# A change to a kernel

A Trainium2 kernel in raw Bass. Each change is traced through the code before it is run; then its result is given, and at the end why.

## The inputs

From the reference program:

~~~python
D_MODEL = 1024
BATCH = 1
SEQ = 1024
DEPTH = 1
DEC_BATCH = 8
DEC_SEQ = 8
PAST_LEN = 1024
PAGE_SIZE = 128
MIX_WIDTH = D_MODEL
LRU_WIDTH = MIX_WIDTH // 2
LRU_BLOCKS = 8
LRU_BLOCK = LRU_WIDTH // LRU_BLOCKS
CONV_WIDTH = 4
LRU_C = 8.0
ATTN_HEADS = 8
HEAD_DIM = (MIX_WIDTH - LRU_WIDTH) // ATTN_HEADS
KV_HEADS = 2
GROUP = ATTN_HEADS // KV_HEADS
WINDOW = 128
ROPE_THETA = 10000.0
N_MEM = 256
X_HEADS = 4
X_HEAD_DIM = D_MODEL // X_HEADS
D_FF = 2816
EPS = 1e-6
Q_WIDTH = ATTN_HEADS * HEAD_DIM
KV_WIDTH = KV_HEADS * HEAD_DIM
IN_COLS = 2 * LRU_WIDTH + Q_WIDTH + 2 * KV_WIDTH
kernel_name = 'hymba_rglru_swa_macaron_memxattn_step'
~~~

The reference program's inputs, by name, type and shape:

~~~text
x_prompt: float32 [1, 1024, 1024]
x_sample: float32 [8, 8, 1024]
mem_prompt: float32 [1, 256, 1024]
cache_mem_k: float32 [1, 8, 256, 4, 256]
cache_mem_v: float32 [1, 8, 256, 4, 256]
cache_swa_k: float32 [1, 8, 128, 2, 64]
cache_swa_v: float32 [1, 8, 128, 2, 64]
state_conv: float32 [1, 8, 3, 512]
state_lru_h: float32 [1, 8, 512]
g_ffn1: float32 [1, 1024]
w1_gate: float32 [1, 1024, 2816]
w1_up: float32 [1, 1024, 2816]
w1_down: float32 [1, 2816, 1024]
g_mix: float32 [1, 1024]
w_in: float32 [1, 1024, 1792]
conv_w: float32 [1, 4, 512]
conv_b: float32 [1, 512]
w_a: float32 [1, 8, 64, 64]
b_a: float32 [1, 512]
w_i: float32 [1, 8, 64, 64]
b_i: float32 [1, 512]
lam: float32 [1, 512]
sink: float32 [1, 8]
g_lru_out: float32 [1, 512]
g_attn_out: float32 [1, 512]
w_out: float32 [1, 1024, 1024]
g_xattn: float32 [1, 1024]
g_mem: float32 [1, 1024]
w_cq: float32 [1, 1024, 1024]
w_ck: float32 [1, 1024, 1024]
w_cv: float32 [1, 1024, 1024]
w_co: float32 [1, 1024, 1024]
g_ffn2: float32 [1, 1024]
w2_gate: float32 [1, 1024, 2816]
w2_up: float32 [1, 1024, 2816]
w2_down: float32 [1, 2816, 1024]
g_final: float32 [1024]
~~~

## The kernel

This version passes the check below. Parts that the changes do not touch are left out, as marked.

~~~python
from contextlib import ExitStack
import numpy as np
import concourse.bass as bass
from concourse import mybir
F32 = mybir.dt.float32
F32R = mybir.dt.float32r
ALU = mybir.AluOpType
ACT = mybir.ActivationFunctionType
AX_X = mybir.AxisListType.X
P = 128
D = 1024
KT = D // P
SEQ = 1024
NS, LS = 8, 8
TS = NS * LS
T = TS + SEQ
# ... lines 17 to 23 left out
WIN = 128
NB = SEQ // WIN
KVH = 2
GRP = NH // KVH
NM = 256
# ... lines 29 to 31 left out
IN_T = (2 * LRU + NH * HD + 2 * KVH * HD) // P
NEG = -1.0e30
CH = [(0, 364), (364, 362), (726, 362)]
NC = len(CH)
M_U, M_G, M_Q, M_K, M_V = 0, 4, 8, 12, 13
DOWN_BANKS = (6, 7, 0, 3, 1, 4, 2, 5)
COLS = {}
_n = 0
for _name, _w in [("g_ffn1", KT), ("g_mix", KT), ("g_xattn", KT), ("g_ffn2", KT), ("g_mem", KT), ("g_final", KT),
                  ("g_lru_out", LT), ("g_attn_out", LT), ("conv_w", 4 * LT), ("conv_b", LT), ("b_a", LT),
                  ("b_i", LT), ("lam", LT), ("sink", NH), ("sink_s", 4), ("h0", LT * NS), ("hist", LT * NS * 3)]:
    COLS[_name] = (_n, _w)
    _n += _w
NCST = _n
# ... lines 46 to 52 stand in the diff
SUM0 = {k: sum(1 if j == "mem" else NC for j in NORMS[:n]) for n, k in enumerate(NORMS)}
SPLIT0 = {k: n * NC * KT for n, k in enumerate(("ffn1", "mix", "cat", "xattn", "co", "ffn2"))}
def groups_before(pair):
    return max(base + (min(pair, b) - a) * each for a, b, base, each in GROUPS if pair > a) if pair else 0
class Steps:
    def __init__(self, eng, sem, base=0):
        self.eng, self.sem, self.base, self.n = eng, sem, base, 0
    def mark(self, ins):
        self.n += 1
        ins.then_inc(self.sem, 1)
        return self.base + self.n
    def done(self, ins):
        self.eng.wait_ge(self.sem, self.mark(ins))
def build(nc, t_in, t_out):
    ctx = ExitStack()
    with ctx:
        def sem(name):
            return ctx.enter_context(nc.semaphore(name))
        START = 16512
        LIMIT = 229344
        def at(name, shape, off, dt=F32):
            size = 4 * int(np.prod(shape[1:]))
            assert off % 32 == 0 and off + size <= LIMIT, (name, off, size)
            return nc.alloc_sbuf_tensor_at(name, shape, dt, offset=off)
        ROW = 4 * T
        X0 = START
        A0 = X0 + KT * ROW
        RS0 = A0 + 2 * KT * ROW
        W0 = RS0 + ROW
        C0 = W0 + 6 * 4096
        P0 = C0 + 928 + 512 + 576
        x = at("x", [P, KT, T], X0)
        act_hi = at("act_hi", [P, KT, T], A0, F32R)
        act_lo = at("act_lo", [P, KT, T], A0 + KT * ROW, F32R)
        rstd = at("rstd", [P, T], RS0)
# ... lines 88 to 93 stand in the diff
        small = at("small", [P, NSM], C0 + 1440)
        ACC0 = P0 + 68608
        lrup = at("lrup", [P, 8, LT], ACC0 + 2 * ROW)
        acc = at("acc", [P, T], ACC0)
        sq = at("sq", [P, T], ACC0 + ROW)
        ff_raw_up = at("ff_raw_up", [P, KT, P], P0)
        ff_raw_down = at("ff_raw_down", [P, KT, P], P0 + 4096)
# ... lines 101 to 108 left out
        mix = at("mix", [P, IN_T, T], P0)
# ... lines 110 to 112 left out
        bd = at("bd", [P, LT, 2, P], P0 + M_V * ROW)
        mem_kT = at("mem_kT", [P, KT, NM], P0 + M_G * ROW)
        mem_v = at("mem_v", [P, 2, D], P0 + M_G * ROW + 8192)
        mem_raw = at("mem_raw", [P, KT, NM], P0 + M_G * ROW + 8192)
        cur = [A0]
        def here(name, shape, dt=F32):
            tns = at(name, shape, cur[0], dt)
            cur[0] += -(-4 * int(np.prod(shape[1:])) // 32) * 32
            assert cur[0] <= RS0, name
            return tns
        rope_cos = here("rope_cos", [P, T])
        rope_sin = here("rope_sin", [P, T])
        masks = here("masks", [P, 2, 2 * WIN])
# ... lines 126 to 131 left out
        v_b = here("v_b", [P, WIN])
        v_n = [here(f"v_n{s}", [P, KVH * HD]) for s in range(2)]
        rot_q = here("rot_q", [P, GRP, WIN])
        rot_k = here("rot_k", [P, WIN])
        st8 = here("st8", [P, 8, NH])
        memn_hi = here("memn_hi", [P, KT, NM], F32R)
        memn_lo = here("memn_lo", [P, KT, NM], F32R)
# ... lines 139 to 163 left out
        ps = ctx.enter_context(nc.psum_tensor("ps", [P, 8, 512], F32))
# ... lines 165 to 167 left out
        def cd(name, j):
            return cst[:, bass.ds(j + COLS[name][0], 1)]
# ... lines 170 to 186 left out
        w_split = [sem(f"w_split{s}") for s in range(2)]
        w_mm = [sem(f"w_mm{s}") for s in range(2)]
# ... lines 189 to 203 left out
        lru_normed = sem("lru_normed")
        swa_tab = sem("swa_tab")
        rope_tab = sem("rope_tab")
        rot_mm, rope_done = sem("rot_mm"), sem("rope_done")
        sc_mm, sc_taken, nmax_done, exp_done, p_done = (
            sem("sc_mm"), sem("sc_taken"), sem("nmax_done"), sem("exp_done"), sem("p_done"))
        pt_mm, pt_ev = sem("pt_mm"), sem("pt_ev")
# ... lines 211 to 216 stand in the diff
        s_rot_mm, s_rope, s_sc_mm, s_nmax, s_exp, s_p = (
            sem("s_rot_mm"), sem("s_rope"), sem("s_sc_mm"), sem("s_nmax"), sem("s_exp"), sem("s_p"))
        s_pt_mm, s_pt_ev, s_pv_mm, s_o_ev = sem("s_pt_mm"), sem("s_pt_ev"), sem("s_pv_mm"), sem("s_o_ev")
        x_tab = sem("x_tab")
        ckv_in = [sem(f"ckv_in{s}") for s in range(2)]
        xq_st, x_sc_mm, x_nmax, x_exp, x_p = sem("xq_st"), sem("x_sc_mm"), sem("x_nmax"), sem("x_exp"), sem("x_p")
        x_pt_mm, x_pt_ev, x_pv_mm, x_o_ev, x_own = (
# ... lines 224 to 230 left out
        def _(sp):
            def load_gu(f, w, t, first=False):
                if not first:
# ... lines 234 to 236 left out
            def load_down(f, w, j, first=False):
                if not first:
# ... lines 239 to 241 left out
            def load_ffn(f, w):
                load_gu(f, w, 1)
                load_down(f, w, 0, first=True)
                load_gu(f, w, 2)
                load_gu(f, w, 3)
                with sp.Fori(1, FI - 1) as i:
# ... lines 248 to 251 left out
            def load_pairs(a, b):
                with sp.Fori(a, b) as p:
                    for s in range(2):
                        sp.wait_ge(w_split[s], p)
# ... lines 256 to 258 left out
            for c, (o, n) in enumerate(CH):
                sp.dma_start(x[:, :, o:o + n], t_in["x"][:, :, o:o + n]).then_inc(x_in[c], 16)
                if c == 0:
                    load_gu(f, t_in["w_ffn1"], 0, first=True)
# ... lines 263 to 269 left out
            load_pairs(1, PAIR_KV + 1)
            sp.wait_ge(w_mm[1], groups_before(PAIR_KV))
            for dst, src in ((rotm, "rotm"), (rope_cos, "cos"), (rope_sin, "sin"), (ident, "ident")):
                sp.dma_start(dst[:, :], t_in[src]).then_inc(rope_tab, 16)
            sp.dma_start(masks[:, :, :], t_in["masks"]).then_inc(swa_tab, 16)
# ... lines 275 to 280 left out
            load_pairs(PAIR_KV + 1, PAIR_CO)
            sp.wait_ge(w_mm[1], groups_before(PAIR_CO))
# ... lines 283 to 289 left out
            with sp.Fori(1, NS // 2) as i:
# ... lines 291 to 293 left out
            load_pairs(PAIR_CO + 1, PAIRS)
            f = ffn["ffn2"]
            sp.wait_ge(act_lo_done, SPLIT0["co"] + NC * KT)
            sp.wait_ge(w_split[0], PAIRS)
            sp.wait_ge(w_split[1], PAIRS)
            load_gu(f, t_in["w_ffn2"], 0, first=True)
            load_ffn(f, t_in["w_ffn2"])
        @block.gpsimd
        def _(pool):
            def split(raw, hi, lo, steps, last=None):
                one = ones[:, :].unsqueeze(1).to_broadcast([P, KT, P])
                steps.done(pool.tensor_tensor(hi[:, :, :], raw[:, :, :], one, ALU.mult))
                ins = pool.tensor_tensor(lo[:, :, :], raw[:, :, :], hi[:, :, :].bitcast(F32), ALU.subtract)
                steps.done(ins) if last is None else ins.then_inc(last, 1)
            def split_gu(f, t, s):
                pool.wait_ge(f["gu_in"], (t + 1) * 32)
                steps = Steps(pool, f["pool_own"], t * 3)
                split(w_raw[0], w_hi[s], w_lo[s], steps)
                split(ff_raw_up, up_hi[s], up_lo[s], steps, f["gu_split"])
            def split_down(f, j):
                pool.wait_ge(f["dn_in"], (j + 1) * 32)
                steps = Steps(pool, f["pool_dn"], j * 3)
                split(w_raw[1], dn_hi[0], dn_lo[0], steps)
                split(ff_raw_down, dn_hi[1], dn_lo[1], steps, f["dn_split"])
            def split_ffn(f):
# ... lines 319 to 323 left out
                with pool.Fori(1, FI - 1) as i:
# ... lines 325 to 332 left out
            def split_plain(s, p):
                pool.wait_ge(w_in[s], (p + 1) * 16)
                split(w_raw[s], w_hi[s], w_lo[s], Steps(pool, w_pool, p * 2 + s), w_split[s])
            f = ffn["ffn1"]
            pool.wait_ge(ones_set, 1)
            split_gu(f, 0, 0)
            split_ffn(f)
# ... lines 340 to 350 stand in the diff
            split_gu(f, 0, 0)
            pool.wait_ge(w_mm[1], groups_before(PAIRS))
            split_ffn(f)
        @block.tensor
        def _(pe):
            def three(out, pairs, first, last):
                ins = None
                for n, (wh, wl, ah, al) in enumerate(pairs):
                    end = last and n == len(pairs) - 1
                    pe.matmul(out, wh, ah, start=(first and n == 0), stop=False)
                    pe.matmul(out, wh, al, start=False, stop=False)
                    ins = pe.matmul(out, wl, ah, start=False, stop=end)
                return ins
            def product(out, wh, wl, c, feed):
                o, n = CH[c]
                for k in range(KT):
                    if feed:
                        pe.wait_ge(act_lo_done, SPLIT0[feed] + c * KT + k + 1)
                    ins = three(out, [(wh[:, k, :], wl[:, k, :], act_hi[:, k, o:o + n], act_lo[:, k, o:o + n])],
                                k == 0, k == KT - 1)
                return ins
# ... lines 372 to 378 left out
            def gu(f, t, s, feed=None, taken=None, norm=None):
                pe.wait_ge(f["gu_split"], t + 1)
                for c, (o, n) in enumerate(CH):
                    if taken:
                        taken(c)
                    product(ps[:, c, 0:n], w_hi[s], w_lo[s], c, feed).then_inc(f["gate_mm"], 1)
# ... lines 385 to 387 left out
            def down(f, j, t_before):
                pe.wait_ge(f["dn_split"], j + 1)
                for n_ in range(KT * NC):
# ... lines 391 to 398 left out
                    three(ps[:, bank, 0:n], [(dn_hi[s][:, m, :], dn_lo[s][:, m, :], hid_hi[s][:, o:o + n],
                                              hid_lo[s][:, o:o + n]) for s in range(2)], True, True)\
                        .then_inc(f["dn_mm"], 1)
            def ffn_layer(f, key, before):
# ... lines 403 to 415 left out
                with pe.Fori(1, FI) as i:
# ... lines 417 to 420 left out
            def tile(stage, p, s, n0, feed=None, norm=None):
                pe.wait_ge(w_split[s], p + 1)
                for c, (o, n) in enumerate(CH):
                    pe.wait_ge(g_ev[stage], n0 + c + 1)
                    ins = product(ps[:, 3 * s + c, 0:n], w_hi[s], w_lo[s], c, feed)
                    ins.then_inc(w_mm[s], 1)
                    if norm and c == 1:
                        sum_squares(norm, CH, KT)
            def plain(stage, pair0, pairs, feed, norm=None):
                tile(stage, pair0, 0, 0, feed=feed, norm=norm)
                tile(stage, pair0, 1, NC)
                with pe.Fori(1, pairs) as i:
                    for s in range(2):
                        tile(stage, i + pair0, s, i * (2 * NC) + s * NC)
            pe.wait_ge(ones_set, 1)
            ffn_layer(ffn["ffn1"], "ffn1", lambda: None)
            def lru_gates(ct):
                pe.wait_ge(conv_back, ct + 1)
                if ct == 0:
                    pe.wait_ge(bd_in, 16)
                    pe.wait_ge(ssq_ev, SUM0["mix"] + NC)
                for j in range(2 * NC):
# ... lines 443 to 446 left out
                    pe.matmul(ps[:, 6 + n_ % 2, 0:n], bd[:, ct, j // NC, :], mix[:, M_U + ct, o:o + n],
                              start=True, stop=True).then_inc(lru_mm, 1)
            plain("in", PAIR_IN, 4, "mix", norm="mix")
# ... lines 450 to 453 left out
            pe.wait_ge(lru_ev, LT * 2 * NC)
            sum_squares("lru", CH, LT)
            pe.wait_ge(ssq_ev, SUM0["lru"] + NC)
            sum_squares("mem", [(0, NM)], 1)
            pe.wait_ge(ssq_ev, SUM0["mem"] + 1)
            pe.wait_ge(g_ev["in"], 6 + 3 * IN_T)
            pe.wait_ge(rope_tab, 64)
# ... lines 461 to 472 stand in the diff
                pe.wait_ge(rope_done, b + 1)
                pe.wait_ge(sc_taken, b + 1)
                for h in range(NH):
                    kv, g = divmod(h, GRP)
                    r = slice(kv * HD, kv * HD + HD)
                    for half in range(2):
                        k = k_r[1 - s] if half == 0 else k_r[s]
                        ins = pe.matmul(ps[:, h // 2, (h % 2) * 256 + half * WIN:(h % 2) * 256 + half * WIN + WIN],
# ... lines 481 to 487 stand in the diff
                pe.wait_ge(pt_ev, b * 2 + kv + 1)
                for g in range(GRP):
                    for half in range(2):
                        ins = pe.transpose(ps[:, 4 + half, g * WIN:(g + 1) * WIN],
# ... lines 492 to 548 stand in the diff
            pe.matmul(ps[:, 6, 256:256 + TS], rotm[:, :], mix[:, M_K, 0:TS], start=True, stop=True)\
              .then_inc(s_rot_mm, 1)
            pe.wait_ge(pt_ev, NB * 2 + 1)
            for b in range(NS):
                pe.transpose(ps[0:LS, 4 + b // 4, (b % 4) * P:(b % 4 + 1) * P], mix[:, M_V, b * LS:(b + 1) * LS],
                             ident[:, :]).then_inc(s_rot_mm, 1)
            pe.wait_ge(s_rope, 1)
            pe.wait_ge(sc_taken, NB + 1)
            for b in range(NS):
                for kv in range(KVH):
                    r = slice(kv * HD, kv * HD + HD)
                    q = qs_r[r, b, :, :]
                    out = ps[32 * (b % 4):32 * (b % 4) + 32, (b // 4) * 2 + kv, 0:WIN + LS]
                    pe.matmul(out[:, 0:WIN], q, kc_T[r, b, :], start=True, stop=True)
                    ins = pe.matmul(out[:, WIN:WIN + LS], q, ks_r[r, b * LS:(b + 1) * LS], start=True, stop=True)
            ins.then_inc(s_sc_mm, 1)
            pe.wait_ge(s_p, 1)
            for t in range(4):
                pe.transpose(ps[:, 2, t * P:(t + 1) * P], ss_m[:, t, 0:WIN], ident[:, :])
                ins = pe.transpose(ps[0:LS, 3, t * P:(t + 1) * P], ss_m[:, t, WIN:WIN + LS], ident[:, :])
            ins.then_inc(s_pt_mm, 1)
            pe.wait_ge(s_pt_ev, 3)
            for b in range(NS):
                for kv in range(KVH):
                    t, j = (b // 4) * 2 + kv, b % 4
                    r = slice(kv * HD, kv * HD + HD)
                    out = ps[r, 6, b * 32:(b + 1) * 32]
                    pe.matmul(out, v_c[:, b, r], pcs_T[:, t, 32 * j:32 * j + 32], start=True, stop=False)
                    ins = pe.matmul(out, vs_n[:, b, r], pns_T[:, t, 32 * j:32 * j + 32], start=False, stop=True)
            ins.then_inc(s_pv_mm, 1)
            sum_squares("attn", CH, LT)
            plain("out", PAIR_OUT, 4, "cat")
# ... lines 581 to 583 left out
            def x_scores(b, half, s):
                pe.wait_ge(xq_st, b + 1)
                pe.wait_ge(x_exp, b + 1)
                for h in range(XH):
                    for d in range(2):
                        pe.matmul(ps[:, h // 2, (h % 2) * NM:(h % 2 + 1) * NM], xq_b[:, 2 * h + d, :],
                                  mem_kT[:, 2 * h + d, :], start=(d == 0), stop=(d == 1))
                pe.wait_ge(ckv_in[s], half * 32 + 32)
                for h in range(XH):
                    for d in range(2):
                        ins = pe.matmul(ps[32 * h:32 * h + 32, 2, 0:NM], qs_b[:, 2 * h + d, :],
                                        ck_T[s][:, 2 * h + d, :], start=(d == 0), stop=(d == 1))
                ins.then_inc(x_sc_mm, 1)
            def x_turn(b, s):
# ... lines 598 to 600 left out
                for h in range(XH):
                    for mt in range(2):
                        pe.transpose(ps[:, 3 + mt, h * P:(h + 1) * P], xs_m[s][:, h, mt * P:(mt + 1) * P],
                                     x_id[:, :])
                for mt in range(2):
                    ins = pe.transpose(ps[:, 5, mt * P:(mt + 1) * P], ys_m[s][:, mt * P:(mt + 1) * P], x_id[:, :])
                ins.then_inc(x_pt_mm, 1)
            def x_weigh(b, s):
                pe.wait_ge(x_pt_ev, b + 2)
                for kt in range(KT):
                    for mt in range(2):
                        pe.matmul(ps[:, 6 + kt // 4, (kt % 4) * P:(kt % 4 + 1) * P],
                                  mem_v[:, mt, kt * P:(kt + 1) * P], xp_T[:, mt, kt // 2, :],
                                  start=(mt == 0), stop=(mt == 1))
                for kt in range(KT):
                    for mt in range(2):
                        h = kt // 2
                        ins = pe.matmul(ps[:, 5, 256 + kt * LS:256 + (kt + 1) * LS],
                                        cv_n[s][:, mt, kt * P:(kt + 1) * P], yp_T[:, mt, 32 * h:32 * h + LS],
                                        start=(mt == 0), stop=(mt == 1))
                ins.then_inc(x_pv_mm, 1)
            def x_step(b, half, s, more=True):
                if more:
# ... lines 624 to 627 left out
            with pe.Fori(0, NB // 2 - 1) as i:
                x_step(i * 2, i, 0)
                x_step(i * 2 + 1, i, 1)
            x_step(NB - 2, NB // 2 - 1, 0)
            x_step(NB - 1, NB // 2 - 1, 1, more=False)
# ... lines 633 to 636 left out
        def _(act):
            def squares(key, tiles, src, ready):
                for m in range(tiles):
                    square(key, m, src(m), ready)
            def square(key, m, src, ready):
                ready(m)
                if not (isinstance(m, int) and m == 0):
                    act.wait_ge(sq_used, m + SQ0[key])
                act.activation(sq[:, :], src, ACT.Square).then_inc(sq_done, 1)
# ... lines 646 to 648 left out
            def hi_parts(key, src, gain=None, ready=None):
                for c, (o, n) in enumerate(CH):
                    if ready:
                        ready(c)
                    for k in range(KT):
                        act.activation(act_hi[:, k, o:o + n], src(k)[:, o:o + n], ACT.Copy,
# ... lines 655 to 664 left out
            def ffn_layer(f, after):
                ffn_tile(f, 0, 0, None)
                ffn_tile(f, 1, 1, None)
                with act.Fori(1, FI) as i:
# ... lines 669 to 680 left out
            ffn_layer(ffn["ffn1"], "mix")
            hi_parts("mix", x_tile, "g_mix")
            rms("mix", T)
            for ct in range(LT):
                act.wait_ge(conv_done, ct + 1)
                act.activation(mix[:, M_U + ct, :], t_conv[:, :], ACT.Copy).then_inc(conv_back, 1)
            act.wait_ge(g_ev["in"], 6 + 8 * NC)
            act.activation(mix[:, M_G:M_G + LT, :], mix[:, M_G:M_G + LT, :], ACT.Gelu_apprx_tanh)\
# ... lines 689 to 709 left out
            squares("lru", LT, lambda m: mix[:, M_U + m, :], lambda m: None)
# ... lines 711 to 715 left out
            act.activation(memn_hi[:, :, :], mem_raw[:, :, :], ACT.Copy).then_inc(memn_hi_done, 1)
# ... lines 717 to 722 left out
            def take_v(b, s):
                act.wait_ge(vt_mm, b + 1)
                act.activation(v_n[s][:, :], ps[:, 7, WIN:2 * WIN], ACT.Copy).then_inc(vt_ev, 1)
            def block_step(b, s, more=True):
                for kv in range(KVH):
                    act.wait_ge(pt_mm, b * 2 + kv + 1)
                    act.activation(p_T[:, :, kv * GRP:(kv + 1) * GRP, :], ps[:, 4:6, :], ACT.Copy)\
                       .then_inc(pt_ev, 1)
                if more:
                    exps(b + 1, 1 - s)
                    take_v(b + 1, 1 - s)
            act.sem_inc(pt_ev, 1)
            exps(0, 0)
            take_v(0, 0)
            with act.Fori(0, NB // 2 - 1) as i:
                block_step(i * 2, 0)
                block_step(i * 2 + 1, 1)
            block_step(NB - 2, 0)
            act.wait_ge(rope_done, NB)
            act.wait_ge(vt_ev, NB)
            act.dma_start(t_out["k_prompt"], k_r[1][:, :]).then_inc(stored, 16)
            act.dma_start(t_out["v_prompt"], v_n[1][:, :]).then_inc(stored, 16)
            block_step(NB - 1, 1, more=False)
# ... lines 746 to 770 left out
            act.dma_start(t_out["mem_k"], mem_kT[:, :, :]).then_inc(stored, 16)
            act.dma_start(t_out["mem_v"], mem_v[:, :, :]).then_inc(stored, 16)
# ... lines 773 to 780 left out
            act.wait_ge(w_mm[1], groups_before(PAIR_CQ))
# ... lines 782 to 804 left out
            act.wait_ge(x_pv_mm, NB)
            act.wait_ge(x_o_ev, 1 + NB)
            hi_parts("co", lambda k: xq[:, k, :])
            plain_squares("co", "ffn2")
            act.wait_ge(w_mm[1], groups_before(PAIRS))
# ... lines 810 to 819 left out
        def _(dve):
            own = Steps(dve, dve_own)
            def take_out(out, src):
                return dve.tensor_scalar(out, src, 1.0, None, ALU.mult)
            def add_square(key, m):
                dve.wait_ge(sq_done, m + (SQ0[key] + 1))
                if isinstance(m, int) and m == 0:
# ... lines 827 to 839 left out
            def lo_parts(key, src, gain=None):
                for c, (o, n) in enumerate(CH):
                    for k in range(KT):
                        dve.wait_ge(act_hi_done, SPLIT0[key] + c * KT + k + 1)
                        hi = act_hi[:, k, o:o + n].bitcast(F32)
                        if gain:
                            ins = dve.scalar_tensor_tensor(out=act_lo[:, k, o:o + n], in0=src(k)[:, o:o + n],
                                                           scalar=c_(gain, k), in1=hi, op0=ALU.mult,
                                                           op1=ALU.subtract)
                        else:
                            ins = dve.tensor_tensor(act_lo[:, k, o:o + n], src(k)[:, o:o + n], hi, ALU.subtract)
                        ins.then_inc(act_lo_done, 1)
# ... lines 852 to 883 left out
            def ffn_layer(f, key, after):
# ... lines 885 to 889 left out
                with dve.Fori(1, FI) as i:
# ... lines 891 to 906 left out
            def scaled_take(stage, s, p, dst):
                for c, (o, n) in enumerate(CH):
                    dve.wait_ge(w_mm[s], slot_groups(stage, p, c))
                    dve.tensor_tensor(dst[:, o:o + n], ps[:, 3 * s + c, 0:n], rstd[:, o:o + n], ALU.mult)\
                       .then_inc(g_ev[stage], 1)
            def slot_groups(stage, p, c):
                a, _, base, each = GROUPS[0] if stage == "in" else GROUPS[2]
                return p * each + (base - a * each + c + 1)
# ... lines 915 to 939 left out
            ffn_layer(ffn["ffn1"], "ffn1", "mix")
            lo_parts("mix", x_tile, "g_mix")
            dve.sem_inc(g_ev["in"], 6)
            inverse_rms("mix", D)
            def take_in(a, b):
                with dve.Fori(a, b) as p:
                    for s in range(2):
                        scaled_take("in", s, p, mix[:, bass.ds(p * 2 + s, 1), :].squeeze(1))
            take_in(0, 2)
            own.base, own.n = own.base + own.n, 0
            dve.wait_ge(g_ev["in"], 6 + 4 * NC)
            for ct in range(LT):
                u = mix[:, M_U + ct, :]
# ... lines 953 to 963 left out
                for d in (1, 2, 3):
# ... lines 965 to 967 left out
                    for n_, (to, src) in enumerate(parts):
                        ins = dve.scalar_tensor_tensor(out=to, in0=src, scalar=w, in1=to, op0=ALU.mult, op1=ALU.add)
                        if d == 3 and n_ == 2:
                            ins.then_inc(conv_done, 1)
                        else:
                            own.done(ins)
            take_in(2, 4)
            def lru_tile(ct):
                u, g = mix[:, M_U + ct, :], mix[:, M_G + ct, :]
# ... lines 977 to 1000 left out
            for m in range(8, IN_T):
                if m < 8 + LT:
                    lru_tile(m - 8)
                scaled_take("in", m % 2, m // 2, mix[:, m, :])
            def norm_tiles(first, gain, before):
                for ct in range(LT):
                    tile_ = mix[:, first + ct, :]
# ... lines 1008 to 1022 left out
            dve.tensor_tensor(memn_lo[:, :, :], mem_raw[:, :, :], memn_hi[:, :, :].bitcast(F32), ALU.subtract)\
               .then_inc(memn_lo_done, 1)
            dve.memset(k_r[1][:, :], 0.0)
            own.done(dve.memset(v_n[1][:, :], 0.0))
            own.done(dve.tensor_scalar(st8[:, 7, :], c_("sink", 0, NH), HD ** 0.5, None, ALU.mult))
            dve.sem_inc(sc_taken, 1)
            dve.sem_inc(o_ev, 1)
            dve.sem_inc(kv_ev, 1)
            dve.wait_ge(rope_tab, 64)
            def blk(b):
# ... lines 1033 to 1094 stand in the diff
            dve.tensor_tensor(rot_q[:, :, 0:TS], ps[:, 6, 0:256].rearrange("p (g w) -> p g w", g=GRP),
                              over(sin, GRP, TS), ALU.mult)
            dve.tensor_tensor(rot_k[:, 0:TS], ps[:, 6, 256:256 + TS], sin, ALU.mult)
            dve.tensor_tensor(q_r[:, :, 0:TS], mix[:, M_Q:M_Q + GRP, 0:TS], over(cos, GRP, TS), ALU.mult)
            own.done(dve.tensor_tensor(ks_r[:, :], mix[:, M_K, 0:TS], cos, ALU.mult))
            dve.tensor_tensor(qs_r[:, :, :, :].rearrange("p b g t -> p g b t"),
                              q_r[:, :, 0:TS].rearrange("p g (b t) -> p g b t", b=NS),
                              rot_q[:, :, 0:TS].rearrange("p g (b t) -> p g b t", b=NS), ALU.add)
            dve.tensor_tensor(ks_r[:, :], ks_r[:, :], rot_k[:, 0:TS], ALU.add).then_inc(s_rope, 1)
# ... lines 1104 to 1117 left out
            dve.tensor_copy(mix[:, M_Q:M_Q + GRP, 0:TS].rearrange("p g (b t) -> p g b t", b=NS),
# ... lines 1119 to 1124 left out
            def cat_tile(k):
                return mix[:, M_U + k, :] if k < LT else mix[:, M_Q + k - LT, :]
            lo_parts("cat", cat_tile)
            def plain_residual(stage, pair0, key):
                def take(m, p, s):
                    to = x[:, m, :] if isinstance(m, int) else x[:, bass.ds(m, 1), :].squeeze(1)
                    for c, (o, n) in enumerate(CH):
                        dve.wait_ge(w_mm[s], slot_groups(stage, p, c))
                        dve.tensor_tensor(to[:, o:o + n], ps[:, 3 * s + c, 0:n], to[:, o:o + n], ALU.add)\
# ... lines 1134 to 1136 left out
                for s in range(2):
                    take(s, pair0, s)
                with dve.Fori(1, KT // 2) as i:
                    for s in range(2):
                        take(i * 2 + s, i + pair0, s)
                dve.wait_ge(g_ev[stage], 6 + NC * KT)
            plain_residual("out", PAIR_OUT, "xattn")
# ... lines 1144 to 1146 left out
            with dve.Fori(0, KT // 2) as i:
                for s in range(2):
                    scaled_take("cq", s, i + PAIR_CQ, xq[:, bass.ds(i * 2 + s, 1), :].squeeze(1))
            dve.wait_ge(g_ev["cq"], 6 + NC * KT)
            def xcol(b):
                return bass.ds(b * P + TS, P)
            def x_stage(b):
                dve.tensor_copy(qs_b[:, :, :], xq[:, :, bass.ds(b * LS, 32)])
                dve.tensor_copy(xq_b[:, :, :], xq[:, :, xcol(b)]).then_inc(xq_st, 1)
            def x_soft(b, s, steps):
                dve.wait_ge(x_sc_mm, b + 1)
                steps.mark(dve.tensor_reduce(xst[:, s, 0, :], ps[:, 0:2, :].rearrange("p a (h w) -> p (a h) w", w=NM),
                                             AX_X, ALU.max))
                steps.done(dve.tensor_reduce(yst[:, 4 * s:4 * s + 1], ps[:, 2, 0:NM], AX_X, ALU.max))
# ... lines 1161 to 1163 left out
            def x_norm(b, s, steps):
                dve.wait_ge(x_exp, b + 2)
                steps.mark(dve.reciprocal(xst[:, s, 3, :], xst[:, s, 2, :]))
                steps.done(dve.reciprocal(yst[:, 4 * s + 3:4 * s + 4], yst[:, 4 * s + 2:4 * s + 3]))
# ... lines 1168 to 1171 left out
            X_STEPS = 4
            def x_take(b):
                dve.wait_ge(x_pv_mm, b + 1)
                take_out(xq[:, :, xcol(b)], ps[:, 6:8, :].rearrange("p a (k w) -> p (a k) w", w=P))
                dve.tensor_copy(xq[:, :, bass.ds(b * LS, LS)],
                                ps[:, 5, 256:256 + TS].rearrange("p (k w) -> p k w", w=LS)).then_inc(x_o_ev, 1)
            def x_step(b, s, more=True, stage=True):
                if more:
                    steps = Steps(dve, x_own, (b + 1) * X_STEPS)
                    x_soft(b + 1, 1 - s, steps)
                    if stage:
                        x_stage(b + 2)
                    x_norm(b + 1, 1 - s, steps)
# ... lines 1185 to 1187 left out
            first = Steps(dve, x_own, 0)
            x_soft(0, 0, first)
            x_stage(1)
            x_norm(0, 0, first)
            with dve.Fori(0, NB // 2 - 1) as i:
                x_step(i * 2, 0)
                x_step(i * 2 + 1, 1)
            x_step(NB - 2, 0, stage=False)
            x_step(NB - 1, 1, more=False)
            dve.wait_ge(x_o_ev, 1 + NB)
# ... lines 1198 to 1205 left out
_OUTS = {
    "y": (P, KT, T), "mem_k": (P, KT, NM), "mem_v": (P, 2, D), "k_prompt": (P, WIN), "v_prompt": (P, KVH * HD),
    "k_sample": (P, NS, WIN), "v_sample": (WIN, NS, KVH * HD), "small": (P, NSM),
}
def tables():
    half = HD // 2
    inv = (10000.0 ** (-np.arange(half) / half)).astype(np.float32)
    pos = np.concatenate([np.tile(1024 + np.arange(LS), NS), np.arange(SEQ)]).astype(np.float32)
    ang = np.tile(inv, P // half)[:, None] * pos[None, :]
    rot = np.zeros((P, P), np.float32)
    for m in range(P):
        if m % HD < half:
            rot[m + half, m] = -1.0
        else:
            rot[m - half, m] = 1.0
    i, j = np.arange(WIN)[:, None], np.arange(2 * WIN)[None, :]
    band = np.where((j > i) & (j <= i + WIN), 0.0, NEG).astype(np.float32)
    start = np.where(j >= WIN, band, np.float32(NEG))
    masks = np.stack([start, band], axis=1)
    tok, key = (np.arange(P) % LS)[:, None], np.arange(WIN + LS)[None, :]
    mask_s = np.where((key > tok) & (key <= tok + WIN), 0.0, NEG).astype(np.float32)
    return {"cos": np.cos(ang).astype(np.float32), "sin": np.sin(ang).astype(np.float32), "rotm": rot,
            "ident": np.eye(P, dtype=np.float32), "masks": np.ascontiguousarray(masks), "mask_s": mask_s}
def kernel(**inputs):
    import concourse.bacc as bacc
    from concourse.bass_utils import run_bass_kernel_spmd
    a = {k: np.asarray(v) for k, v in inputs.items()}
    def per_tile(v):
        return v.reshape(-1, P).T
    def lhs_tiles(w):
        k, m = w.shape
        return w.reshape(k // P, P, m // P, P).transpose(2, 1, 0, 3)
    heads = [kv * GRP + g for g in range(GRP) for kv in range(KVH)]
    perm = np.concatenate([np.arange(h * HD, (h + 1) * HD) for h in heads])
    w_in = a["w_in"][0]
# ... lines 1241 to 1247 stand in the diff
    def ffn_weights(n):
        return np.stack([lhs_tiles(a[f"w{n}_gate"][0]), lhs_tiles(a[f"w{n}_up"][0]),
                         a[f"w{n}_down"][0].reshape(FT, P, KT, P)], axis=1)
    tokens = np.concatenate([a["x_sample"].reshape(TS, D), a["x_prompt"][0]])
    def feature_major(v):
        return v.T.reshape(-1, P, v.shape[0]).transpose(1, 0, 2)
    bd = np.zeros((P, LT, 2, P), np.float32)
    nb = LRU // 8
    for g in range(8):
        r = slice((g % 2) * nb, (g % 2 + 1) * nb)
# ... lines 1258 to 1260 left out
    sink_s = np.tile(np.repeat(sink.reshape(KVH, GRP).T, LS, axis=0), (4, 2))
    parts = {
# ... lines 1263 to 1266 left out
        "conv_w": np.concatenate([per_tile(a["conv_w"][0, j]) for j in range(4)], axis=1),
        "sink": np.tile(sink, (P, 1)),
        "sink_s": sink_s,
        "h0": a["state_lru_h"][0].T.reshape(LT, P, NS).transpose(1, 0, 2).reshape(P, LT * NS),
        "hist": a["state_conv"][0].transpose(2, 0, 1).reshape(LT, P, NS, 3).transpose(1, 0, 2, 3)
        .reshape(P, LT * NS * 3),
    }
    host = {
        "x": feature_major(tokens),
        "cst": np.concatenate([parts[k] for k in COLS], axis=1),
        "w_ffn1": ffn_weights(1), "w_ffn2": ffn_weights(2), "w_plain": plain, "bd": bd,
        "mem": feature_major(a["mem_prompt"][0]),
        "kc": a["cache_swa_k"][0].transpose(2, 3, 0, 1).reshape(P, NS, WIN),
        "vc": a["cache_swa_v"][0].transpose(1, 0, 2, 3).reshape(WIN, NS, KVH * HD),
        "ck": a["cache_mem_k"][0].reshape(NS, NM, KT, P).transpose(0, 3, 2, 1),
        "cv": a["cache_mem_v"][0].reshape(NS, 2, P, D).transpose(0, 2, 1, 3),
        **tables(),
    }
    host = {k: np.ascontiguousarray(v) for k, v in host.items()}
# ... lines 1286 to 1291 left out
    y = o["y"].transpose(2, 1, 0).reshape(T, D)
    small = o["small"]
    conv_p = small[:, SM_CP:SM_CS].reshape(P, LT, 3).transpose(2, 1, 0).reshape(1, 1, 3, LRU)
    conv_s = small[:, SM_CS:SM_HP].reshape(P, LT, NS, 3).transpose(2, 3, 1, 0).reshape(1, NS, 3, LRU)
    h_p = small[:, SM_HP:SM_HS].T.reshape(1, 1, LRU)
    h_s = small[:, SM_HS:].reshape(P, LT, NS).transpose(2, 1, 0).reshape(1, NS, LRU)
    return (
        y[TS:].reshape(1, SEQ, D), y[:TS].reshape(NS, LS, D),
        o["mem_k"].transpose(2, 1, 0).reshape(1, 1, NM, XH, XD),
        o["mem_v"].transpose(1, 0, 2).reshape(1, 1, NM, XH, XD),
        o["k_prompt"].T.reshape(1, 1, WIN, KVH, HD), o["v_prompt"].reshape(1, 1, WIN, KVH, HD),
        conv_p, h_p,
        o["k_sample"].transpose(1, 2, 0).reshape(1, NS, WIN, KVH, HD),
        o["v_sample"].transpose(1, 0, 2).reshape(1, NS, WIN, KVH, HD),
        conv_s, h_s,
    )
~~~

## The check

Each version is built for the chip and then run in the instruction-level simulator with its race detector on. The run must end, and the outputs must be finite and agree with the reference within bounds. A version can fail by a data race, a semaphore race, a deadlock, NaN or inf, wrong values, a read of memory that it has not written, or a refusal by the build. The simulator fills memory that was never written with NaN and refuses most reads of bytes that still belong to an earlier tile.

## Change 1, to the kernel above

~~~diff
--- before.py
+++ after.py
@@ -46,7 +46,7 @@
 SM_CP, SM_CS, SM_HP, SM_HS = 0, LT * 3, LT * 3 + LT * NS * 3, LT * 3 + LT * NS * 3 + LT
 NSM = SM_HS + LT * NS
 PAIR_IN, PAIR_KV, PAIR_OUT, PAIR_CQ, PAIR_CO, PAIRS = 0, 7, 15, 19, 23, 27
-GROUPS = [(PAIR_IN, PAIR_KV, 0, NC), (PAIR_KV, PAIR_OUT, 7 * NC, 1), (PAIR_OUT, PAIRS, 7 * NC + 8, NC)]
+GROUPS = [(PAIR_IN, PAIR_KV, 0, NC), (PAIR_KV, PAIR_OUT, 7 * NC, 0), (PAIR_OUT, PAIRS, 7 * NC, NC)]
 NORMS = ("ffn1", "mix", "lru", "mem", "attn", "xattn", "ffn2", "final")
 _TILES = {"lru": LT, "mem": 1, "attn": LT}
 SQ0 = {k: sum(_TILES.get(j, KT) for j in NORMS[:n]) for n, k in enumerate(NORMS)}
@@ -88,6 +88,8 @@
         w_raw = [at(f"w_raw{s}", [P, KT, P], W0 + s * 4096) for s in range(2)]
         w_hi = [at(f"w_hi{s}", [P, KT, P], W0 + 8192 + s * 4096, F32R) for s in range(2)]
         w_lo = [at(f"w_lo{s}", [P, KT, P], W0 + 16384 + s * 4096, F32R) for s in range(2)]
+        w_hi2 = at("w_hi2", [P, 2, KT, P], W0 + 8192, F32R)
+        w_lo2 = at("w_lo2", [P, 2, KT, P], W0 + 16384, F32R)
         assert NCST * 4 <= 928 and NSM * 4 <= 576
         cst = at("cst", [P, NCST], C0)
         ones = at("ones", [P, P], C0 + 928)
@@ -211,6 +213,7 @@
         vt_mm, vt_ev = sem("vt_mm"), sem("vt_ev")
         pv_mm, o_ev = sem("pv_mm"), sem("o_ev")
         kv_ev = sem("kv_ev")
+        rot_ev, v_st, mem_mm = sem("rot_ev"), sem("v_st"), sem("mem_mm")
         swa_own = sem("swa_own")
         mem_in = sem("mem_in")
         kvc_in = sem("kvc_in")
@@ -340,11 +343,26 @@
             for s in range(2):
                 pool.wait_ge(f["up_mm"], (FT - 1 + s) * NC)
                 split_plain(s, 0)
-            for pair0, pair1, base, each in GROUPS:
-                with pool.Fori(max(pair0, 1), pair1) as p:
+            def split_pairs(first, last, pair0, base):
+                with pool.Fori(first, last) as p:
                     for s in range(2):
-                        pool.wait_ge(w_mm[s], p * each + (base - pair0 * each))
+                        pool.wait_ge(w_mm[s], p * NC + (base - pair0 * NC))
                         split_plain(s, p)
+            split_pairs(1, PAIR_KV + 1, PAIR_IN, 0)
+            for s in range(2):
+                pool.wait_ge(mem_mm, 1 + s)
+                split_plain(s, PAIR_KV + 1)
+            with pool.Fori(1, NB // 2) as i:
+                for s in range(2):
+                    pool.wait_ge(mem_mm, i * 4)
+                    split_plain(s, i * 2 + PAIR_KV)
+                for s in range(2):
+                    pool.wait_ge(mem_mm, i * 4 + (1 + s))
+                    split_plain(s, i * 2 + (PAIR_KV + 1))
+            for s in range(2):
+                pool.wait_ge(mem_mm, 2 * NB)
+                split_plain(s, PAIR_OUT)
+            split_pairs(PAIR_OUT + 1, PAIRS, PAIR_OUT, 7 * NC)
             f = ffn["ffn2"]
             pool.wait_ge(w_mm[0], groups_before(PAIRS))
             pool.wait_ge(stored, 16 * 9)
@@ -461,12 +479,13 @@
             def blk(b):
                 return bass.ds(b * WIN + TS, WIN)
             def rotate(b):
-                if not isinstance(b, int) or b > 0:
-                    pe.wait_ge(o_ev, b)
+                if not (isinstance(b, int) and b == 0):
+                    pe.wait_ge(rot_ev, b)
+                if not isinstance(b, int) or b > 1:
+                    pe.wait_ge(o_ev, b - 1)
+                    pe.wait_ge(vt_ev, b - 1)
+                    pe.wait_ge(kv_ev, b * 2 - 3)
                 pe.matmul(ps[:, 6, :], rotm[:, :], mix[:, M_Q:M_Q + GRP, blk(b)], start=True, stop=True)
-                if not isinstance(b, int) or b > 0:
-                    pe.wait_ge(vt_ev, b)
-                    pe.wait_ge(kv_ev, b * 2 - 1)
                 pe.matmul(ps[:, 7, 0:WIN], rotm[:, :], mix[:, M_K, blk(b)], start=True, stop=True)\
                   .then_inc(rot_mm, 1)
             def scores(b, s):
@@ -481,7 +500,7 @@
                                         q_r[r, g, :], k[r, :], start=True, stop=True)
                 ins.then_inc(sc_mm, 1)
             def turn_v(b):
-                pe.wait_ge(rope_done, b + 1)
+                pe.wait_ge(v_st, b + 1)
                 pe.wait_ge(kv_ev, b * 2 + 1)
                 pe.transpose(ps[:, 7, WIN:2 * WIN], v_b[:, :], ident[:, :]).then_inc(vt_mm, 1)
             def turn_p(b, s, kv):
@@ -492,57 +511,56 @@
                                            s_m[s][:, kv * GRP + g, half * WIN:(half + 1) * WIN], ident[:, :])
                 ins.then_inc(pt_mm, 1)
             def weigh(b, s, kv):
+                pe.wait_ge(pt_ev, b * 2 + kv + 2)
                 for half in range(2):
                     v = v_n[1 - s] if half == 0 else v_n[s]
                     ins = pe.matmul(ps[kv * HD:(kv + 1) * HD, 6, :], v[:, kv * HD:(kv + 1) * HD],
                                     p_T[:, half, kv * GRP:(kv + 1) * GRP, :], start=(half == 0), stop=(half == 1))
                 return ins
-            def memory_tile(b, s):
-                pe.wait_ge(w_split[s], b + (PAIR_KV + 1))
-                pe.wait_ge(kv_ev, b * 2 + s + 1)
-                if s == 0:
-                    pe.wait_ge(vt_ev, b + 1)
-                for mt in range(1 if s == 0 else 2):
-                    for k in range(KT):
-                        if s == 0:
-                            out = ps[:, 7, 256:512]
-                            ins = three(out, [(w_hi[0][:, k, :], w_lo[0][:, k, :], memn_hi[:, k, :],
-                                               memn_lo[:, k, :])], k == 0, k == KT - 1)
-                        else:
-                            r = slice(mt * P, (mt + 1) * P)
-                            out = ps[:, 7, 256 + mt * P:256 + (mt + 1) * P]
-                            ins = three(out, [(memn_hi[:, k, r], memn_lo[:, k, r], w_hi[1][:, k, :],
-                                               w_lo[1][:, k, :])], k == 0, k == KT - 1)
-                ins.then_inc(w_mm[s], 1)
-            def block_step(b, s, more=True):
+            def memory_tile(b, s, j):
+                for slot in ((j,) if s == 0 else (0, 1)):
+                    pe.wait_ge(w_split[slot], b + (PAIR_KV + 1))
+                pe.wait_ge(kv_ev, b * 2 + j + 1)
+                out = ps[:, 7, 256:512]
+                for k in range(KT):
+                    if s == 0:
+                        ins = three(out, [(w_hi[j][:, k, :], w_lo[j][:, k, :], memn_hi[:, k, :],
+                                           memn_lo[:, k, :])], k == 0, k == KT - 1)
+                    else:
+                        r = slice(j * P, (j + 1) * P)
+                        ins = three(out, [(memn_hi[:, k, r], memn_lo[:, k, r], w_hi2[:, :, k, :],
+                                           w_lo2[:, :, k, :])], k == 0, k == KT - 1)
+                ins.then_inc(mem_mm, 1)
+            def block_step(b, s, more=True, rot=True):
                 if more:
-                    rotate(b + 1)
+                    scores(b + 1, 1 - s)
                 pe.wait_ge(p_done, b + 1)
                 turn_p(b, s, 0)
-                if more:
-                    pe.wait_ge(rope_done, b + 2)
-                memory_tile(b, 0)
+                if rot:
+                    rotate(b + 2)
                 turn_p(b, s, 1)
-                if more:
-                    scores(b + 1, 1 - s)
-                if not more:
+                pe.wait_ge(vt_ev, b + 1)
+                if rot:
+                    pe.wait_ge(rot_ev, b + 3)
+                else:
                     pe.wait_ge(o_ev, b + 1)
-                pe.wait_ge(pt_ev, b * 2 + 2)
+                memory_tile(b, s, 0)
                 weigh(b, s, 0)
-                memory_tile(b, 1)
-                pe.wait_ge(pt_ev, b * 2 + 3)
+                memory_tile(b, s, 1)
                 weigh(b, s, 1).then_inc(pv_mm, 1)
                 if more:
                     turn_v(b + 1)
             rotate(0)
             scores(0, 0)
+            rotate(1)
+            pe.wait_ge(rot_ev, 2)
             turn_v(0)
             pe.wait_ge(memn_lo_done, 1)
             with pe.Fori(0, NB // 2 - 1) as i:
                 block_step(i * 2, 0)
                 block_step(i * 2 + 1, 1)
-            block_step(NB - 2, 0)
-            block_step(NB - 1, 1, more=False)
+            block_step(NB - 2, 0, rot=False)
+            block_step(NB - 1, 1, more=False, rot=False)
             pe.wait_ge(kvc_in, 48)
             pe.wait_ge(o_ev, NB + 1)
             pe.matmul(ps[:, 6, 0:GRP * TS], rotm[:, :], mix[:, M_Q:M_Q + GRP, 0:TS], start=True, stop=True)
@@ -1033,62 +1051,81 @@
                 return bass.ds(b * WIN + TS, WIN)
             def over(ap, n, w):
                 return ap.unsqueeze(1).to_broadcast([P, n, w])
-            SWA_STEPS = 13
-            def rope(b, s, steps):
-                cos, sin = rope_cos[:, blk(b)], rope_sin[:, blk(b)]
+            def rope_read(b):
+                sin = rope_sin[:, blk(b)]
                 dve.wait_ge(rot_mm, b + 1)
-                if not (isinstance(b, int) and b == 0):
-                    dve.wait_ge(sc_mm, b)
-                    dve.wait_ge(vt_mm, b)
                 dve.tensor_tensor(rot_q[:, :, :], ps[:, 6, :].rearrange("p (g w) -> p g w", g=GRP),
                                   over(sin, GRP, WIN), ALU.mult)
-                steps.mark(dve.tensor_tensor(rot_k[:, :], ps[:, 7, 0:WIN], sin, ALU.mult))
+                dve.tensor_tensor(rot_k[:, :], ps[:, 7, 0:WIN], sin, ALU.mult).then_inc(rot_ev, 1)
+            def rope(b, s, steps):
+                cos = rope_cos[:, blk(b)]
                 dve.tensor_tensor(q_r[:, :, :], mix[:, M_Q:M_Q + GRP, blk(b)], over(cos, GRP, WIN), ALU.mult)
-                dve.tensor_copy(v_b[:, :], mix[:, M_V, blk(b)])
                 steps.done(dve.tensor_tensor(k_r[s][:, :], mix[:, M_K, blk(b)], cos, ALU.mult))
+                dve.wait_ge(rot_ev, b + 1)
                 dve.tensor_tensor(q_r[:, :, :], q_r[:, :, :], rot_q[:, :, :], ALU.add)
                 dve.tensor_tensor(k_r[s][:, :], k_r[s][:, :], rot_k[:, :], ALU.add).then_inc(rope_done, 1)
-            def softmax(b, s, steps, mask):
+            def add_mask(b, s, mask):
                 dve.wait_ge(sc_mm, b + 1)
                 dve.tensor_tensor(s_m[s][:, :, :], ps[:, 0:4, :].rearrange("p a (h w) -> p (a h) w", w=2 * WIN),
                                   over(mask, NH, 2 * WIN), ALU.add).then_inc(sc_taken, 1)
+            def maxima(b, s, steps):
                 dve.wait_ge(sc_taken, b + 2)
                 steps.done(dve.tensor_reduce(st8[:, 0, :], s_m[s][:, :, :], AX_X, ALU.max))
                 steps.done(dve.tensor_tensor(st8[:, 0, :], st8[:, 0, :], st8[:, 7, :], ALU.max))
                 steps.done(dve.tensor_scalar(st8[:, 1, :], st8[:, 0, :], -(HD ** -0.5), None, ALU.mult))
                 dve.tensor_tensor(st8[:, 2, :], st8[:, 1, :], c_("sink", 0, NH), ALU.add).then_inc(nmax_done, 1)
+            def probabilities(b, s, steps):
                 dve.wait_ge(exp_done, b + 1)
                 steps.done(dve.tensor_tensor(st8[:, 5, :], st8[:, 3, :], st8[:, 4, :], ALU.add))
                 steps.done(dve.reciprocal(st8[:, 6, :], st8[:, 5, :]))
                 dve.tensor_tensor(s_m[s][:, :, :], s_m[s][:, :, :],
                                   st8[:, 6, :].unsqueeze(2).to_broadcast([P, NH, 2 * WIN]), ALU.mult)\
                    .then_inc(p_done, 1)
-            STEPS_A_BLOCK = 7
-            def block_step(b, s, mask, more=True):
-                steps = Steps(dve, swa_own, (b + 1) * STEPS_A_BLOCK)
+            def stage_v(b):
+                if not (isinstance(b, int) and b == 0):
+                    dve.wait_ge(vt_mm, b)
+                take_out(v_b[:, :], mix[:, M_V, blk(b)]).then_inc(v_st, 1)
+            ROPE_STEPS, SWA_STEPS = 1, 5
+            def block_step(b, s, more=True, rot=True):
+                steps = Steps(dve, swa_own, b * (ROPE_STEPS + SWA_STEPS) + (2 * ROPE_STEPS + SWA_STEPS))
                 if more:
-                    rope(b + 1, 1 - s, steps)
-                dve.wait_ge(w_mm[0], b + (groups_before(PAIR_KV) + 1))
-                take_out(mem_kT[:, bass.ds(b, 1), :].squeeze(1), ps[:, 7, 256:512]).then_inc(kv_ev, 1)
+                    add_mask(b + 1, 1 - s, masks[:, 1, :])
+                if rot:
+                    rope_read(b + 2)
                 if more:
-                    softmax(b + 1, 1 - s, steps, mask)
-                    assert steps.n == STEPS_A_BLOCK
-                dve.wait_ge(w_mm[1], b + (groups_before(PAIR_KV) + 1))
-                take_out(mem_v[:, :, bass.ds(b * P, P)], ps[:, 7, 256:512].rearrange("p (m d) -> p m d", m=2))\
-                   .then_inc(kv_ev, 1)
+                    maxima(b + 1, 1 - s, steps)
+                if rot:
+                    rope(b + 2, s, steps)
+                if more:
+                    stage_v(b + 1)
+                for j in range(2):
+                    dve.wait_ge(mem_mm, b * 2 + j + 1)
+                    if s == 0:
+                        to, src = mem_kT[:, bass.ds(b + j, 1), :].squeeze(1), ps[:, 7, 256:512]
+                    else:
+                        to, src = mem_v[:, j, bass.ds(b * P - P, 2 * P)], ps[:, 7, 256:512]
+                    take_out(to, src).then_inc(kv_ev, 1)
+                if more:
+                    probabilities(b + 1, 1 - s, steps)
+                    assert steps.n == SWA_STEPS + (ROPE_STEPS if rot else 0)
                 dve.wait_ge(pv_mm, b + 1)
                 take_out(mix[:, M_Q:M_Q + GRP, blk(b)], ps[:, 6, :].rearrange("p (g w) -> p g w", g=GRP))\
-                   .then_inc(o_ev, 1)
+                    .then_inc(o_ev, 1)
             first = Steps(dve, swa_own, 0)
+            rope_read(0)
             rope(0, 0, first)
+            stage_v(0)
             dve.wait_ge(swa_tab, 16)
-            softmax(0, 0, first, masks[:, 0, :])
-            band = masks[:, 1, :]
+            add_mask(0, 0, masks[:, 0, :])
+            maxima(0, 0, first)
+            rope_read(1)
+            rope(1, 1, first)
+            probabilities(0, 0, first)
             with dve.Fori(0, NB // 2 - 1) as i:
-                block_step(i * 2, 0, band)
-                block_step(i * 2 + 1, 1, band)
-            block_step(NB - 2, 0, band)
-            block_step(NB - 1, 1, None, more=False)
+                block_step(i * 2, 0)
+                block_step(i * 2 + 1, 1)
+            block_step(NB - 2, 0, rot=False)
+            block_step(NB - 1, 1, more=False, rot=False)
             own.base, own.n = own.base + own.n, 0
             dve.wait_ge(s_rot_mm, 1)
             cos, sin = rope_cos[:, 0:TS], rope_sin[:, 0:TS]
@@ -1241,7 +1278,8 @@
     q0 = 2 * LRU
     w_in = np.concatenate([w_in[:, :q0], w_in[:, q0:q0 + NH * HD][:, perm], w_in[:, q0 + NH * HD:]], axis=1)
     w_out = np.concatenate([a["w_out"][0][:LRU], a["w_out"][0][LRU:][perm]], axis=0)
-    kv_tiles = np.stack([lhs_tiles(a["w_ck"][0]), lhs_tiles(a["w_cv"][0])], axis=1).reshape(2 * KT, P, KT, P)
+    kv_tiles = np.stack([lhs_tiles(a[w][0]).reshape(KT // 2, 2, P, KT, P) for w in ("w_ck", "w_cv")], axis=1)
+    kv_tiles = kv_tiles.reshape(2 * KT, P, KT, P)
     plain = np.concatenate([lhs_tiles(w_in), kv_tiles, lhs_tiles(w_out), lhs_tiles(a["w_cq"][0]),
                             lhs_tiles(a["w_co"][0])])
     plain = plain.reshape(PAIRS, 2, P, KT, P).transpose(1, 0, 2, 3, 4)
~~~

### Trace

1. Hunks in order.
 - `GROUPS`: the middle entry goes to `each` 0 and the third base to 7*NC = 21; touches `w_mm`.
 - `w_hi2`, `w_lo2`: [P,2,KT,P] views over `w_hi[0..1]`, `w_lo[0..1]`.
 - New semaphores `rot_ev`, `v_st`, `mem_mm`.
 - Pool: split loops for pairs 1..26, gated on `w_mm` or `mem_mm`.
 - PE: `rotate`, `turn_v`, `weigh`, `memory_tile`, `block_step`, prologue; banks 0-7.
 - DVE: rope split into `rope_read` and `rope`; softmax split in three; `stage_v`; evictions of bank 7.
 - Host: `kv_tiles` reordered.

2. `w_mm` counts. Memory tiles no longer increment `w_mm`, so it holds 21 per slot after pair 6. `groups_before(15)`: entries with pair > a give max(21, 21+8*0) = 21. `groups_before(19)` = 21+4*3 = 33, `groups_before(27)` = 57. `slot_groups` for "out" uses `p*3 + (21-45+c+1)`, so p=15, c=0 gives 22. Consistent. SP's `groups_before(PAIR_KV)` is 21. Closed.

3. Pool and SP pairs. SP loads pair p after `w_split[s] >= p`. Pool's `split_pairs(1, 8, 0, 0)` covers p=1..7, waiting `w_mm >= 3p`; p=7 waits 21. Pair 8 (`PAIR_KV+1`) waits `mem_mm >= 1+s`. The loop i=1..3 covers pairs 7+2i (9, 11, 13) and 8+2i (10, 12, 14). Pair 15 waits `mem_mm >= 16`; pairs 16..26 follow, p=16 waiting 3*16+21-45 = 24. Every pair is covered once. The raw buffer's next load waits for `w_split`.

4. Which pair does each block consume? `memory_tile(b,...)` waits `w_split >= b+8`, so pair 7+b is present. Even b uses K: j=0 reads slot 0, j=1 slot 1. Odd b uses V: both slots, for each row half j. Host stack gives [KT/2, 2 kinds, 2 tiles], so pair 7+2i is K tiles 2i, 2i+1 and pair 8+2i is V tiles 2i, 2i+1. It matches.

5. Are slots overwritten early? Pair 8 slot 0 after `mem_mm` 1 (b=0, j=0) and slot 1 after 2: right. Pair 9 waits 4 (both V tiles of b=1): right. Pair 10 waits 5 and 6: right. Pair 14, i=3: 13, 14. Pair 15: 16. Closed by `pool.wait_ge(mem_mm, ...)`. `split`'s `Steps` base `p*2+s` sees one mark per call (the second instruction goes to `w_split`), in the order 2p, 2p+1; right.

6. Operands of `memory_tile`, odd: `w_hi2[:, :, k, :]` as moving is [P,2,128], 256 columns; `w_hi[0]` occupies W0+8192 and `w_hi[1]` W0+12288, so the view covers both, and `w_lo2` ends at W0+24576 = C0. Output `ps[:,7,256:512]` is 256 columns. Stationary `memn_hi[:,k,r]` is 128 columns. `three`'s third product is wl*ah, i.e. `memn_lo` times `w_hi2`: fine. Written under other names, the bytes are ordered by `w_split` on both slots. The evict for odd b, `mem_v[:, j, bass.ds(b*P-P, 2*P)]`: b=1 gives 0..255, b=7 gives 768..1023. For even b, `mem_kT[b+j]` covers 0..7. Does `mem_v` overlie `mem_raw`? Yes (same offset). First write follows `mem_mm`, after PE's `memn_lo_done` wait; DVE itself issued the memn_lo read and ACT's read preceded `memn_hi_done`. Closed. The loop-variable index `b+j` with j=0 adds nothing.

7. Bank 7: columns 0:128 rot_k, 128:256 v transpose, 256:512 memory. Timeline on PE for b=0: scores(1), turn_p(0,0), rotate(2), turn_p(0,1), `vt_ev>=1`, `rot_ev>=3`, memory_tile(0), weigh, memory_tile(1), weigh, turn_v(1).
 - rotate(2): waits `rot_ev>=2`, `o_ev>=1`, `vt_ev>=1`, `kv_ev>=1`. `o_ev` and `kv_ev` start at 1 by `dve.sem_inc`. Prior bank 7 writer is turn_v(0), drained by `vt_ev>=1`. For b=3: `o_ev>=2`, `vt_ev>=2`, `kv_ev>=3`: block 0's two evictions. Right.
 - memory_tile(0,j=0) waits `kv_ev>=1`, `rot_ev>=3`, `vt_ev>=1`: no reader left on bank 7. j=1 waits `kv_ev>=2`.
 - turn_v(1) waits `v_st>=2`, `kv_ev>=3`: block 0's memory tiles taken.
 Is `vt_ev` seeded? It counts ACT's `take_v`, one each; `act.wait_ge(vt_ev, NB)` agrees with zero seed.
 - Prologue: rotate(1) writes banks 6 and 7 with `rot_ev>=1`; `rot_ev>=2` before turn_v(0). turn_v(0) then waits `kv_ev>=1`. Good.

8. Bank 6: rotate(b+2) writes it, `rot_ev>=b+3` before weigh(b); DVE's o take on `pv_mm`; the next rotate waits `o_ev>=b+2` (rotate(b+3)). At b=6, no rotate: `o_ev >= 7` means blocks 0..5 taken. At b=7: `o_ev>=8`. Good. `o_ev >= NB+1` follows. After the loop the sample rotation also writes bank 6 at columns 256 on.

9. Banks 0-3 and 4-5. scores(b+1) waits `rope_done>=b+2`, `sc_taken>=b+2`: block b's scores added. `weigh` adds `pt_ev >= b*2+kv+2`; the seed makes that the copy of (b,kv). turn_p(b,1) waits `pt_ev>=2b+2`: (b,0) copied. p_T for kv=0 rewritten at block b+1: ACT waits `pt_mm>=2b+3`, issued by PE after weigh(b). The transposes write banks 4-5 in issue order after weigh, and the Trainium skill says matmuls complete in program order, so p_T is free. Closed.

10. DVE deadlock trip, b=0: add_mask(1) needs `sc_mm>=2`; PE scores(1) needs `rope_done>=2`, from the prologue's rope(1). rope_read(2) needs `rot_mm>=3`: PE reaches rotate(2) after turn_p(0,0), needing `p_done>=1` (prologue) and `vt_ev>=1`. maxima(1), rope(2), stage_v(1) waits `vt_mm>=1`, then mem_mm 1 and 2: PE needs `rot_ev>=3`, done. PE between j=0 and j=1 does weigh(0), needing `pt_ev`, ACT copy. ACT order: copy kv0, copy kv1, exps(1), take_v(1). Fine. probabilities(1) needs ACT exps(1), after `nmax_done` 2. take_v(1) needs turn_v(1) after weigh; DVE's o take needs pv_mm 1. No cycle. Last: b=7 on DVE has `more=False`: mem_mm 15, 16, o take. PE b=7 needs `p_done>=8`, `vt_ev>=8`: ACT take_v(7) after turn_v(7) in PE b=6. Good. Pool for V pair needs both slots; pair 8 slot 1 waits mem_mm 2, issued. Fine.

11. DVE data hazards. rope_read(b+2) overwrites `rot_q`, `rot_k`, read by rope(b+1). Is there a completed wait? Trip b=0: rope(1) ended with `rope_done` 2; DVE's `add_mask(1)` waits `sc_mm>=2`, which PE raises after `rope_done>=2`. The prologue's rope_read(1) follows rope(0), with `sc_mm>=1` in between. Closed.
 rope(b+2) overwrites `q_r`, read by scores(b+1): `sc_mm>=b+2` waited in add_mask. `k_r[s]` with s = parity of b+2: last read by scores(b+1) as `k_r[1-s']`: same wait. Prologue rope(1) writes `k_r[1]`, the zeroed block read by scores(0): `sc_mm>=1` waited.
 Within rope, the q_r product precedes a k_r product with `steps.done`; the wait is on the cumulative `swa_own`, incremented only by the later op, while q_r's product carries no increment. An in-order engine finishing the later one covers the earlier, since ScalarE/VectorE queues are strict FIFO. `rot_ev >= b+1` covers rot_q likewise.
 `s_m[1-s]`: add_mask(b+1) overwrites block b-1's probabilities, read by turn_p(b-1). DVE last waited `pv_mm>=b`, after both. For b=0 it is first use. Closed.

12. st8 reuse: maxima(b+1) rewrites `st8[0..2]`, while ACT reads of block b were waited by `exp_done>=b+1` in probabilities(b). ACT's exp writes `st8[3]` again after `nmax_done`; probabilities(b)'s reads of rows 3-6 precede on DVE. Row 2's producer to ACT via nmax_done. The exact `exps` body is left out.

13. Step bases. First: rope(0) 1, maxima(0) 3, rope(1) 1, probabilities 2 = 7 = 2*1+5. Block b base 7+6b; per block maxima 3 + rope 1 + probabilities 2 = 6 = 5+1. b=6 (rot=False) has 5, asserted 5, base 43, reaching 48; b=7 issues no step. Good.

14. v_b: stage_v(b+1) waits `vt_mm>=b+1`, PE's transpose of b. v_n[1-s] rewritten by take_v(b+1) while weigh(b) reads v_n[1-s] as the previous block: turn_v(b+1) follows weigh(b) on PE, and take_v waits it. k_r[1] stored by ACT: `rope_done>=8`, no later write in the blocks. ACT waits are issued before block 7's step; `rope(7)` finishes earlier. v_n similar.

15. After the loop: DVE writes `rot_q` and `q_r` on `s_rot_mm>=1`; PE order puts that after scores(7). `mem_v`, `mem_kT` readers on ACT (the store) rest on omitted lines; `kv_ev` still totals 17. ACT's wait on `groups_before(PAIR_CQ)` = 33 is consistent. PE's sample scores wait `sc_taken >= NB+1`. The Pool's `stored` count is untouched. SP's post-KV loads wait `w_mm[1]` 21; `rotm` and tables overlay act area, whose last reader is the "in" products. Unchanged.

16. Were any omitted waits keyed on old memory counts of `w_mm`? SP's line after `load_pairs(PAIR_KV+1, PAIR_CO)` uses `groups_before(PAIR_CO)` = 45, equal to 21+8*3. The `tile("out")` writes banks 0-5 on `g_ev`, whose seeding is in omitted lines. Pair 15's weights are ready after `mem_mm` 16.

17. Forecast: no fault stands. The riskiest access is `rotate(b+2)` into banks 6 and 7 between a block's transposes, closed by `pe.wait_ge(kv_ev, b * 2 - 3)` with `o_ev`, `vt_ev` and `rot_ev`. Residual doubt lies in omitted lines such as `exps`. A pass is expected.

Verdict before the run: it passes the check (chance of passing: 82 in 100).

### Result

The version read memory that it had not written, or went out of bounds.

~~~text
RuntimeError: Attempt to read data for sbuf tensor w_hi2_59 (id: 16) accessed memory that's potentially conflicting with
  - w_hi0_55 (line 76, 
~~~

## Trying a fix

The message, cut after "line 76, ", refuses a read through `w_hi2` because its bytes conflict with `w_hi0`. `w_hi2` was placed at W0+8192 over `w_hi0` and `w_hi1`. Only the Pool writes there, through `w_hi[s]` in `split_plain`; nothing ever writes `w_hi2`. In odd blocks `memory_tile` reads `w_hi2[:, :, k, :]`, so bytes belonging to the slot tensors are read under another name. `w_split` orders the events, as step 6 argued, but does not change ownership. The added `at("w_hi2", ...)` set this off, and `w_lo2` at W0+16384 repeats the slip. A repair must give writer and readers one tensor per area: allocate the pair tensors alone and make `w_hi[s]`, `w_lo[s]` slices of them. This keeps the 256-column product and all counts, which splitting the matmul by slot would not.

~~~diff
--- before.py
+++ after.py
@@ -87,8 +87,8 @@
         rstd = at("rstd", [P, T], RS0)
         w_raw = [at(f"w_raw{s}", [P, KT, P], W0 + s * 4096) for s in range(2)]
-        w_hi = [at(f"w_hi{s}", [P, KT, P], W0 + 8192 + s * 4096, F32R) for s in range(2)]
-        w_lo = [at(f"w_lo{s}", [P, KT, P], W0 + 16384 + s * 4096, F32R) for s in range(2)]
         w_hi2 = at("w_hi2", [P, 2, KT, P], W0 + 8192, F32R)
         w_lo2 = at("w_lo2", [P, 2, KT, P], W0 + 16384, F32R)
+        w_hi = [w_hi2[:, s, :, :] for s in range(2)]
+        w_lo = [w_lo2[:, s, :, :] for s in range(2)]
         assert NCST * 4 <= 928 and NSM * 4 <= 576
         cst = at("cst", [P, NCST], C0)
~~~

Pool writes and every matmul read now name the same two tensors, so no read crosses ownership. Each slot is still 4096 contiguous bytes per partition at its old address, and the total is unchanged. The slots become access patterns, which printed code already slices and indexes by integers. The remaining risk is a left-out line that needs a tensor handle, or a later fault in the new schedule hidden until now; the traced waits make that the smaller likelihood. Chance of passing: 85 in 100.

The patched version passed the check.

The run confirms that one tensor per area satisfies the check; it ran in the simulator, not on a chip. The patch only quiets the check: same bytes, same program, nothing given up, and `w_lo2` was not tested alone. Corrections: `split_gu` also writes `w_hi[s]`, and that only the Pool writes these slots rests partly on left-out lines; splitting by slot could keep the counts, since `ins.then_inc(mem_mm, 1)` closes each tile; integer indexing of an access pattern is not printed elsewhere.

## Why change 1 failed

The rule is the check's own: the simulator "refuses most reads of bytes that still belong to an earlier tile", however well the read is ordered. Before the change, `memory_tile` read `w_hi[s]` and `w_lo[s]`, the names that `split` writes. On a chip the same bytes would be read, ordered by `pe.wait_ge(w_split[slot], b + (PAIR_KV + 1))` on both slots, so only the checker objects (not run).

The trace in hindsight. Step 6 went wrong. It saw the overlap ("the view covers both") and closed it with "Written under other names, the bytes are ordered by `w_split` on both slots." Ordering answers a race; it does not answer who owns the bytes. The step did not set the read against the check's ownership rule, which was printed before the run. Step 1 already misnamed the new tensors "views": `at` calls `nc.alloc_sbuf_tensor_at` separately for each name.

Step 17's "no fault stands" was false, and it ranked `rotate(b+2)` as the riskiest access, though the new-name read was. Step 9's argument from program-order completion is sound. Step 11's closing of the q_r product also holds: it rests on the `steps.done` wait on the k_r product that follows, and the Trainium skill's VectorE page measured a semaphore, or one intervening DVE op, as removing a stale same-engine read.

To carry over. When a change adds a second `at(...)` allocation over bytes written under another name, check that those bytes are written again under the name being read before that read; a semaphore between writer and reader does not satisfy this simulator's ownership rule, while a slice of one allocation does.
